# A change to a kernel

A Trainium2 kernel in raw Bass. Each change is traced through the code before it is run; then its result is given, and at the end why.

## The inputs

From the reference program:

~~~python
D_MODEL = 1024
BATCH = 1
SEQ = 256
DEPTH = 2
HEAD_DIM = 64
N_Q_HEADS = 8
N_KV_HEADS = 2
GQA_GROUP = N_Q_HEADS // N_KV_HEADS
ATTN_WIDTH = N_Q_HEADS * HEAD_DIM
KV_WIDTH = N_KV_HEADS * HEAD_DIM
QKV_COLS = ATTN_WIDTH + 2 * KV_WIDTH
CONV_WIDTH = D_MODEL - ATTN_WIDTH
IN_COLS = QKV_COLS + 3 * CONV_WIDTH
D_FF = 2752
BLOCK = 128
WINDOW = 128
N_BUCKETS = 32
MAX_DISTANCE = 128
GRID_W = 64
ROPE_THETA = 10000.0
SHORT_K = 3
HYENA_EMB = 33
HYENA_FILTER_WIDTH = 64
HYENA_MIN_DECAY = math.log(1e-2) / 0.3
HYENA_MAX_DECAY = math.log(1e-2) / 1.5
EPS = 1e-6
NEG_INF = -1e30
N_EVEN = (DEPTH + 1) // 2
N_ODD = DEPTH // 2
N_HEADS = D_MODEL // HEAD_DIM
A_HEADS = N_HEADS // 2
A_BRANCHES = ((128, 1), (512, 4), (2048, 16))
B_HEADS = N_HEADS - A_HEADS
B_Q_RANK = D_MODEL // 4
IDX_HEADS = 8
IDX_DIM = 32
TOPK_MAX = 256
C_HEADS = N_HEADS
C_KV_HEADS = C_HEADS // 8
C_WINDOW = 128
D_FF_2 = 2816
NUM_BUCKETS = 32
MAX_DISTANCE_2 = 2048
N_EVEN_2 = (DEPTH + 1) // 2
def setup_inputs(seed=0):
    out = dict(first_inputs(seed))
    for name, value in second_inputs(seed + 1).items():
        if name != "x":
            out[name + "_2"] = value
    return out
def setup_inputs(seed=0):
    import zlib
    import numpy as np
    out = dict(_drawn_inputs(seed))
    spreads = {}
    factors = {'rel_table': 2.869,
     'a_qk_g': 8.0,
     'a_sink': 8.0,
     'b_conv_b': 5.644,
     'c_qk_g': 8.0,
     'd_conv_b': 3.372,
     'd_f_b1': 3.349,
     'd_f_b2': 3.477,
     'd_f_b3': 3.146,
     'd_f_freq': 4.665,
     'final_g_2': 2.867,
     'hyb_cq_g_2': 4.24,
     'swa_sinks_2': 4.274}
    for name, (base, spread) in spreads.items():
        noise = np.random.default_rng([zlib.crc32(name.encode()), seed]).standard_normal(out[name].shape)
        drawn = base * np.exp(spread * noise) if base else spread * noise
        out[name] = __import__('jax').numpy.asarray(drawn.astype(out[name].dtype))
    for name, factor in factors.items():
        out[name] = (out[name] * factor).astype(out[name].dtype)
    return out
~~~

## The kernel

This version passes the check below. Parts that the changes do not touch are left out, as marked.

~~~python
import math
from contextlib import ExitStack
import numpy as np
import concourse.bass as bass
from concourse import mybir
F32 = mybir.dt.float32
BF16 = mybir.dt.bfloat16
ALU = mybir.AluOpType
ACT = mybir.ActivationFunctionType
AX = mybir.AxisListType
P = 128
D = 1024
KD = D // P
S = 256
TT = S // P
NFF = 22
# ... lines 17 to 20 left out
TAKEN = -3e38
SCALE = HD ** -0.5
# ... lines 23 to 26 left out
MODR = 4
AHEAD = 2
LOOPS = 5
PER = 4
NMOD = 18
MOD0 = 3
# ... lines 33 to 48 left out
CST_AT, CST_W = offsets(CST)
CST0_AT, CST0_W = offsets(CST0)
STAGES = [("ffn", 66), ("ab", 26), ("ffn", 66), ("ffn", 66), ("cd", 26), ("ffn", 66),
          ("ffn", 66), ("hy", 33), ("ffn", 66), ("ffn", 66), ("sw", 18), ("ffn", 66)]
FIRST = []
# ... lines 54 to 59 left out
    if kind in ("ab", "cd"):
# ... lines 61 to 67 left out
MIXERS = {
# ... lines 69 to 72 left out
    "sw": dict(chunks=10, values={9}, heads=attention_heads("sw")),
}
def build(nc, stream, wmod, par, cst, cst0, xT, out):
    scratch = nc.dram_tensor("bias_rows", (4, 16, 512), F32)
    with ExitStack() as ctx:
        def sb(name, shape, dt=F32):
            return ctx.enter_context(nc.sbuf_tensor(name, shape, dt))
        def sem(name):
            return ctx.enter_context(nc.semaphore(name))
        land = sb("land", [P, LAND, 3, D])
        ring_hi = sb("ring_hi", [P, RING, 3, D], BF16)
        ring_lo = sb("ring_lo", [P, RING, 3, D], BF16)
        modw = sb("modw", [P, MODR, D])
        macc = sb("macc", [P, D])
        x = sb("x", [P, KD, S])
        sq = sb("sq", [P, KD, S])
        proj = sb("proj", [P, 23, S])
        h_hi = sb("h_hi", [P, KD, S], BF16)
        h_lo = sb("h_lo", [P, KD, S], BF16)
        a_hi = sb("a_hi", [P, 2, S], BF16)
        a_lo = sb("a_lo", [P, 2, S], BF16)
        cq_hi = sb("cq_hi", [P, 2, S], BF16)
        cq_lo = sb("cq_lo", [P, 2, S], BF16)
        qb = sb("qb", [P, 4, S])
        biasT = sb("biasT", [P, 16, 384])
        par_s = sb("par_s", [P, PAR_W])
        cst_s = sb("cst_s", [P, CST_W])
        modT = sb("modT", [P, NMOD, KD])
        ada = sb("ada", [P, 3, KD])
        cond = sb("cond", [P, KD])
        rs = sb("rs", [P, S])
        sig = sb("sig", [P, 2, S])
        act_in = sb("act_in", [P, 2, S])
        prob = sb("prob", [P, 2, TT, S])
        probT = sb("probT", [P, 2, TT * S])
        mx = sb("mx", [P, 2, TT])
        nbias = sb("nbias", [P, 2, TT])
        den = sb("den", [P, 2, TT])
        esink = sb("esink", [P, 2, TT])
        KR = sb("KR", [P, TT, 512])
        KI = sb("KI", [P, TT, 512])
        msk = sb("msk", [P, TT, S])
# ... lines 115 to 120 stand in the diff
        zc = qb
        neg_sink = sb("neg_sink", [P, 24])
        spare = proj[:].rearrange("p c s -> p (c s)")
        f_rows = spare[0:16, 0:2048].rearrange("h (s j) -> h s j", s=4)
        f_taps = spare[:, 2816:4864].rearrange("p (d t c) -> p d t c", d=2, t=TT)
        f_sq = sq[:].rearrange("p k s -> p (k s)").rearrange("p (j c) -> p j c", j=4)
# ... lines 127 to 135 left out
        sqh = sq
# ... lines 137 to 140 left out
        acc = ctx.enter_context(nc.psum_tensor("acc", [P, 4 * 512], F32))
        pw = [ctx.enter_context(nc.psum_tensor(f"pw{i}", [P, 512], F32)) for i in range(2)]
# ... lines 143 to 147 left out
        def pa(name, i=0, w=1, rows=P):
            o, _ = PAR_AT[name]
            return par_s[0:rows, o + i:o + i + w]
        def cs(name, i=0, w=None, rows=P):
            o, full = CST_AT[name]
            return cst_s[0:rows, o + i:o + i + (full if w is None else w)]
        def c0(name, i=0, w=None, rows=P):
            o, full = CST0_AT[name]
            return cst0_s[0:rows, o + i:o + i + (full if w is None else w)]
        accv = acc[:].rearrange("p (k s) -> p k s", s=S)
        land_load = [sem(f"land_load{i}") for i in range(LAND)]
        hi_ready, lo_ready = sem("hi_ready"), sem("lo_ready")
        triple_used = sem("triple_used")
        mod_load = [sem(f"mod_load{i}") for i in range(MODR)]
        mod_used = sem("mod_used")
        mod_mm = sem("mod_mm")
        mod_done = sem("mod_done")
        par_in, cst_in, cst0_in, x_in = sem("par_in"), sem("cst_in"), sem("cst0_in"), sem("x_in")
        zeros_set = sem("zeros_set")
# ... lines 167 to 177 stand in the diff
        scores_ready, nb_ready, exp_done, p_ready = sem("scores_ready"), sem("nb_ready"), sem("exp_done"), sem("p_ready")
        pT_ready, ptb_ready, pv_done, o_evac = sem("pT_ready"), sem("ptb_ready"), sem("pv_done"), sem("o_evac")
        dve_step = sem("dve_step")
        recip_ready, root_ready = sem("recip_ready"), sem("root_ready")
        out_saved = sem("out_saved")
        ffn_no, proj_no, head_no = {}, {}, {}
        nf = np_ = nh = 0
        for i, (kind, _) in enumerate(STAGES):
            if kind == "ffn":
                ffn_no[i] = nf
# ... lines 188 to 192 left out
        NSTAGE = len(STAGES)
        STAGE_OF = {kind: i for i, (kind, _) in enumerate(STAGES)}
        AFTER = [FIRST[i] + -(-blocks // 3) for i, (_, blocks) in enumerate(STAGES)]
        BIAS_IN = {"ab": 16, "hy": 48, "sw": 64}
        ROOT = {"filter": 1}
        for i, (kind, _) in enumerate(STAGES):
            ROOT["norm", i] = len(ROOT) + 1
# ... lines 200 to 206 stand in the diff
        @block.sync
# ... lines 208 to 215 stand in the diff
                src = wmod[g, k] if isinstance(g, int) else wmod[bass.ds(g, 1), k].rearrange("a p n -> p (a n)")
                sp.dma_start(modw[:, k % MODR, :], src).then_inc(mod_load[k % MODR], 16)
            def load_triple(t, slot):
                if not isinstance(t, int) or t >= LAND:
                    sp.wait_ge(lo_ready, t * 3 - 3 * (LAND - 1))
                src = stream[t] if isinstance(t, int) else stream[bass.ds(t, 1)].rearrange("a p n -> p (a n)")
                sp.dma_start(land[:, slot].rearrange("p b n -> p (b n)"), src).then_inc(land_load[slot], 16)
# ... lines 223 to 228 stand in the diff
                if kind != "ffn":
                    for t in range(FIRST[i] + AHEAD, AFTER[i] + AHEAD):
                        load_triple(t, t % LAND)
# ... lines 232 to 243 stand in the diff
                    steps(0)
                with sp.Fori(0, LOOPS - first - last) as it:
                    steps(it + 1 if first else it)
                if last:
                    steps(LOOPS - 1)
                if not last:
                    load_triple(AFTER[i] - 1 + AHEAD, (AFTER[i] - 1 + AHEAD) % LAND)
            sp.wait_ge(affine_ready, KD * (NSTAGE + 1))
            sp.dma_start(out, h).then_inc(out_saved, 16)
            sp.wait_ge(out_saved, 16)
        @block.gpsimd
        def _(pool):
# ... lines 256 to 260 left out
            for sets, before in (([(0, 0, 8)], None), ([(1, 0, 8), (2, 8, 8)], "cd"), ([(3, 0, 16)], "hy")):
                if before is None:
                    pool.wait_ge(filt_mm, 5)
                    pool.wait_ge(filt_dve, 4)
# ... lines 265 to 272 left out
        def _(pe):
            mm = nc.tensor.matmul
            def await_triple(t, blocks=3, it=None):
                n = 3 * t + blocks
                pe.wait_ge(lo_ready, n if it is None else it * (3 * PER) + n)
            def product(o, lhs, rhs, start, stop):
                mm(o, lhs[0], rhs[0], start=start, stop=False, skip_group_check=True)
                mm(o, lhs[0], rhs[1], start=False, stop=False, skip_group_check=True)
                return mm(o, lhs[1], rhs[0], start=False, stop=stop, skip_group_check=True)
            def weights(t, b, i, j, n=P):
# ... lines 283 to 295 stand in the diff
                pe.wait_ge(filt_act, 3)
                pe.wait_ge(rows_ready, 4)
                for d in range(2):
# ... lines 299 to 305 stand in the diff
                m.then_inc(filt_mm, 1)
                pe.wait_ge(filt_dve, 5)
                spectrum(f_sum, f_dif).then_inc(filt_mm, 1)
            def spectrum(a, b):
                for c, src in enumerate((a, b)):
                    for jt in range(TT):
                        for tt in range(TT):
                            m = mm(acc[:, (2 * c + jt) * 512:(2 * c + jt + 1) * 512],
                                   cs("CS"[c], tt * 256 + jt * P, P), src[:, tt, :], start=(tt == 0), stop=(tt == TT - 1))
                return m
            def mod_sum(g):
                pe.wait_ge(mod_used, (g + 1) * KD)
                if not isinstance(g, int) or g:
                    pe.wait_ge(mod_done, g)
                for j in range(KD):
                    m = mm(pmod[:, j:j + 1], macc[:, j * P:(j + 1) * P], cs("ones", 0, 1), start=True, stop=True)
                m.then_inc(mod_mm, 1)
            def sumsq(n):
                for k in range(KD):
                    pe.wait_ge(sq_ready, KD * n + k + 1)
                    m = mm(pssq[:, 0:S], cs("ones"), sq[:, k, :], start=(k == 0), stop=(k == KD - 1))
                m.then_inc(ssq_ready, 1)
            def ffn(i):
                f0, t0 = ffn_no[i] * NFF, FIRST[i]
                def up(j, it=None):
                    off = (it or 0) * PER if it is None or isinstance(it, int) else it * PER
# ... lines 332 to 334 left out
                    for b in range(2):
                        if b:
                            await_triple(t0 + j, 2, it)
                        for k in range(KD):
                            if j == 0 and b == 0:
                                pe.wait_ge(h_ready, KD * i + k + 1)
# ... lines 341 to 343 left out
                def down(j, it=None):
                    off = (it or 0) * PER if it is None or isinstance(it, int) else it * PER
                    pe.wait_ge(act_ready, off + (f0 + j + 1))
                    await_triple(t0 + j, 3, it)
# ... lines 348 to 353 stand in the diff
                       skip_group_check=True)
                up(0)
                def steps(it):
                    for s in range(PER):
                        up(1 + s, it)
                        if s == PER - 1 and with_mod(i):
                            mod_sum(it + (MOD0 + LOOPS * ffn_no[i]))
                        down(s, it)
                if i == 0:
                    steps(0)
                    with pe.Fori(0, LOOPS - 1) as it:
                        steps(it + 1)
                else:
                    with pe.Fori(0, LOOPS) as it:
                        steps(it)
                up(NFF - 1)
                down(NFF - 2)
                down(NFF - 1)
            def project(i, kind):
                n0, m0 = proj_no[i], MIXERS[kind]
                for c in range(m0["chunks"]):
# ... lines 375 to 379 left out
                    def first_of_next():
                        if c and c % 3 == 0:
                            m.then_inc(triple_used, 1)
# ... lines 383 to 389 left out
                    else:
                        for k in range(KD):
                            if c == 0:
                                pe.wait_ge(h_ready, KD * i + k + 1)
# ... lines 394 to 398 left out
            def attention(i, kind):
# ... lines 400 to 405 left out
                def scores(n):
                    qc, a, kc, vc, bias, masked, _, oc = heads[n]
# ... lines 408 to 413 left out
                    for tt in range(TT):
                        o = pw[g % 2][:, tt * S:(tt + 1) * S]
                        m = mm(o, src[64 * a:64 * a + 64, qc, tt * P:(tt + 1) * P], proj[64 * a:64 * a + 64, kc, :],
                               start=(tt == 0), stop=(bias is None), skip_group_check=True)
                        if bias is not None:
                            m = mm(o, cs("anti"), biasT[:, bias, (1 - tt) * P:(1 - tt) * P + S], start=False,
                                   stop=not masked, skip_group_check=True)
                        if masked:
                            m = mm(o, cs("ident"), msk[:, tt, :], start=False, stop=True, skip_group_check=True)
                    m.then_inc(scores_ready, 1)
                def turn(n):
# ... lines 425 to 428 left out
                    for kt in range(TT):
                        for tt in range(TT):
                            o = (g % 2) * 512 + kt * S + tt * P
                            m = nc.tensor.transpose(acc[:, o:o + P], prob[:, g % 2, tt, kt * P:(kt + 1) * P], cs("ident"))
                    m.then_inc(pT_ready, 1)
                def values(n):
                    qc, a, kc, vc, bias, masked, _, oc = heads[n]
# ... lines 436 to 451 left out
            def project_out(i, kind):
                lead = STAGES[i][1] - KD
                pe.wait_ge(o_evac, (head_no[i] + len(MIXERS[kind]["heads"])) // 2)
                for j in range(KD):
                    c = lead + j
                    t = FIRST[i] + c // 3
                    await_triple(t, c % 3 + 1)
# ... lines 459 to 464 stand in the diff
                pe.wait_ge(mix_dve, step)
                for c in range(5):
                    m = mm(accv[:, c, :], cs("blk"), sqh[:, c, :], start=(c % 2 == 0), stop=True, skip_group_check=True)
                    if c == 0:
                        m.then_inc(triple_used, 1)
                m.then_inc(mix_mm, 1)
            def long_conv():
                pe.wait_ge(mix_dve, 4)
                for tt in range(TT):
                    for ct in range(4):
                        o = tt * 512 + ct * P
                        m = nc.tensor.transpose(acc[:, o:o + P], zc[:, ct, tt * P:(tt + 1) * P], cs("ident"))
# ... lines 477 to 480 left out
                for ct in range(4):
                    o = pw[ct // 2][:, (ct % 2) * S:(ct % 2 + 1) * S]
                    for n, (src, tab) in enumerate(((YR, "Ci"), (YN, "Si"))):
                        for jt in range(TT):
                            m = mm(o, src[:, jt, ct * P:(ct + 1) * P], cs(tab, jt * S, S),
# ... lines 486 to 488 left out
            def indexer(i):
                pe.wait_ge(mix_dve, 6)
                for k in range(2):
                    m = mm(accv[:, 0, :], cs("ones"), sqh[:, k, :], start=(k == 0), stop=(k == 1))
# ... lines 493 to 500 left out
                m.then_inc(triple_used, 1)
# ... lines 502 to 511 left out
                for r in range(4):
                    tt, hc = r // 2, r % 2
                    pe.wait_ge(mix_act, 2 + r)
                    for b in range(4):
# ... lines 516 to 524 stand in the diff
                if kind == "ffn":
                    ffn(i)
                    continue
                project(i, kind)
                if kind == "ab":
                    head_norms(1)
                if kind == "cd":
                    head_norms(2)
                    pe.wait_ge(mix_dve, 3)
                    for c in range(5):
                        m = mm(accv[:, c, :], cs("rot"), proj[:, c, :], start=(c % 2 == 0), stop=True, skip_group_check=True)
# ... lines 536 to 541 left out
            sumsq(NSTAGE)
        @block.scalar
        def _(act):
            fn = nc.scalar.activation
            act.wait_ge(par_in, 16)
            fn(cond[:], pa("cT", 0, KD), ACT.Silu).then_inc(cond_done, 1)
            for which, n in enumerate((8, 8, 8, 16)):
                act.wait_ge(filt_mm, which + 1)
                fn(f_rows[0:n, which, :], acc[0:n, which * 512:(which + 1) * 512], ACT.Copy, scale=8.0).then_inc(rows_ready, 1)
            for l in range(3):
                act.wait_ge(filt_dve, l + 1)
                fn(fh(l), ft(0), ACT.Sin).then_inc(filt_act, 1)
            def root(what, t):
# ... lines 555 to 565 stand in the diff
                if static and t >= NT:
                    return
                act.wait_ge(land_load[t % LAND], 16 * (t // LAND + 1) if static else it * (16 * PER // LAND) + 16 * (t // LAND + 1))
                if not static or t >= RING:
                    act.wait_ge(triple_used, t - RING + 1 if static else it * PER + (t - RING + 1))
                for b in range(3):
                    fn(ring_hi[:, t % RING, b, :], land[:, t % LAND, b, :], ACT.Copy).then_inc(hi_ready, 1)
            def silu(f, j, it=None):
                off = 0 if it is None else it * PER
                act.wait_ge(gu_ready, off + (f * NFF + j + 1))
                fn(sig[:, j % 2, :], pw[j % 2][:, 0:S], ACT.Silu).then_inc(silu_done, 1)
                act.wait_ge(gated_ready, off + (f * NFF + j + 1))
                fn(a_hi[:, j % 2, :], act_in[:, j % 2, :], ACT.Copy).then_inc(a_hi_ready, 1)
# ... lines 579 to 581 left out
            for i, (kind, blocks) in enumerate(STAGES):
                norm(i)
                if kind == "ffn":
                    def steps(it):
                        for s in range(PER):
                            silu(ffn_no[i], 1 + s, it)
                    silu(ffn_no[i], 0)
                    first, last = int(i == 0), int(i == NSTAGE - 1)
                    if first:
                        steps(0)
                    with act.Fori(0, LOOPS - first - last) as it:
                        steps(it + 1 if first else it)
                    if last:
                        steps(LOOPS - 1)
                    silu(ffn_no[i], NFF - 1)
                    continue
                for c in range(MIXERS[kind]["chunks"]):
                    if c % 3 == 0:
                        split_high(FIRST[i] + c // 3 + AHEAD)
                    act.wait_ge(proj_mm, proj_no[i] + c + 1)
# ... lines 602 to 612 stand in the diff
                    fn(widx[:].rearrange("p t e -> p (t e)"), pssq[:, 0:16], ACT.Copy, scale=IDX_SCALE).then_inc(mix_act, 1)
                    for r in range(4):
                        act.wait_ge(mix_mm, 9 + r)
                        if r >= 2:
                            act.wait_ge(mix_dve, 8 + r - 2)
                        fn(relu[:, r % 2], acc[:].rearrange("p (b s) -> p b s", b=4)[:, :, 0:S], ACT.Relu).then_inc(mix_act, 1)
                for t in range(FIRST[i] + c // 3 + AHEAD + 1, AFTER[i]):
                    split_high(t)
                heads = MIXERS[kind]["heads"]
                for n in range(len(heads) + 1):
                    g = head_no[i] + n
                    if n < len(heads):
# ... lines 625 to 628 left out
                        for tt in range(TT):
                            ins = fn(prob[:, g % 2, tt, :], pw[g % 2][:, tt * S:(tt + 1) * S], ACT.Exp, scale=SCALE,
                                     bias=nbias[:, g % 2, tt:tt + 1], accum_out=den[:, g % 2, tt:tt + 1])
                        if sink is not None:
                            ins = fn(esink[:, g % 2, :], nbias[:, g % 2, :], ACT.Exp, bias=sink_col(sink))
                        ins.then_inc(exp_done, 1)
                    if n >= 1:
# ... lines 636 to 639 left out
                        fn(probT[:, b, :], acc[:, b * 512:(b + 1) * 512], ACT.Copy).then_inc(ptb_ready, 1)
                for t in range(AFTER[i], AFTER[i] + AHEAD):
                    split_high(t)
            norm(NSTAGE)
        @block.vector
        def _(dve):
            v = nc.vector
            steps = [0]
            def done(ins):
                steps[0] += 1
                ins.then_inc(dve_step, 1)
                dve.wait_ge(dve_step, steps[0])
            def rsqrt(what, dst, src, scale):
                done(v.tensor_scalar(dst, src, scale, EPS, ALU.mult, ALU.add))
# ... lines 654 to 656 left out
            done(v.tensor_scalar(neg_sink[:], par_s[:, PAR_AT["sinkA"][0]:PAR_AT["sinkA"][0] + 24], -1.0, None, ALU.mult))
            def filter_network():
                for l in range(3):
                    dve.wait_ge(filt_mm, 5 + l)
                    done(v.tensor_scalar(ft(0), pw[0][0:64, 0:S], pa("fb", l, 1, 64), pa("ff", 0, 1, 64), ALU.add, ALU.mult))
                    done(v.tensor_scalar(ft(1), ft(0), 1 / (2 * math.pi), MAGIC, ALU.mult, ALU.add))
                    done(v.tensor_scalar(ft(1), ft(1), MAGIC, None, ALU.subtract))
# ... lines 664 to 669 stand in the diff
                        dve.wait_ge(filt_mm, 8 + 2 * d + tt)
                        ins = v.tensor_tensor(f_taps[:, d, tt, :], acc[:, (2 * d + tt) * 512:(2 * d + tt + 1) * 512],
                                              c0("decay", tt * 512, 512), ALU.mult)
                done(ins)
                done(v.memset(f_taps[0:1, 1, 0, :], 0.0))
                taps = f_taps.rearrange("p d t c -> p (d t) c")
# ... lines 676 to 681 stand in the diff
                for jt in range(TT):
                    v.tensor_tensor(KR[:, jt, :], acc[:, jt * 512:(jt + 1) * 512], norm_c, ALU.mult)
                    ins = v.tensor_tensor(KI[:, jt, :], acc[:, (2 + jt) * 512:(3 + jt) * 512], norm_c, ALU.mult)
                done(ins)
            def mod_block(g, k):
                dve.wait_ge(mod_load[k % MODR], g * (16 * KD // MODR) + 16 * (k // MODR + 1))
                if k == 0:
                    ins = v.tensor_scalar(macc[:], modw[:, 0, :], cond[:, 0:1], None, ALU.mult)
                else:
                    dve.wait_ge(mod_used, g * KD + k)
                    ins = v.scalar_tensor_tensor(macc[:], modw[:, k % MODR, :], cond[:, k:k + 1], macc[:], ALU.mult, ALU.add)
                ins.then_inc(mod_used, 1)
            def mod_finish(g):
                dve.wait_ge(mod_mm, g + 1)
                o = PAR_AT["bmod"][0]
                if isinstance(g, int):
                    dst, bias = modT[:, g, :], par_s[:, o + g * KD:o + (g + 1) * KD]
                else:
                    dst = modT[:, bass.ds(g, 1), :].rearrange("p a k -> p (a k)")
# ... lines 701 to 732 stand in the diff
                if static and t >= NT:
                    return
                for b in range(3):
                    n = 3 * t + b + 1
                    dve.wait_ge(hi_ready, n if static else it * (3 * PER) + n)
                    v.tensor_tensor(ring_lo[:, t % RING, b, :], land[:, t % LAND, b, :], ring_hi[:, t % RING, b, :],
                                    ALU.subtract).then_inc(lo_ready, 1)
            def split_output(c, n):
                done(v.tensor_copy(h_hi[:, c:c + n, :], sq[:, c:c + n, :]))
                done(v.tensor_tensor(h_lo[:, c:c + n, :], sq[:, c:c + n, :], h_hi[:, c:c + n, :], ALU.subtract))
            def residual(i):
# ... lines 744 to 751 stand in the diff
                f0, t0 = ffn_no[i] * NFF, FIRST[i]
                def gated(j, it=None):
                    off = (it or 0) * PER if it is None or isinstance(it, int) else it * PER
                    dve.wait_ge(silu_done, off + (f0 + j + 1))
                    if t0 + j > 1 or not isinstance(off, int):
                        dve.wait_ge(triple_used, off + (t0 + j - 1))
                    v.tensor_tensor(act_in[:, j % 2, :], sig[:, j % 2, :], pw[j % 2][:, S:2 * S], ALU.mult).then_inc(gated_ready, 1)
                    dve.wait_ge(a_hi_ready, off + (f0 + j + 1))
                    v.tensor_tensor(a_lo[:, j % 2, :], act_in[:, j % 2, :], a_hi[:, j % 2, :], ALU.subtract).then_inc(act_ready, 1)
                    split_low(t0 + j + AHEAD, it)
# ... lines 762 to 773 stand in the diff
                with dve.Fori(0, LOOPS - first - last) as it:
                    steps(it + 1 if first else it)
                if last:
                    steps(LOOPS - 1)
                gated(NFF - 1)
            def head_norms(i, kind, step):
# ... lines 780 to 785 left out
                v.scalar_tensor_tensor(proj[:, 0:4, :], proj[:, 0:4, :], pa(g, 0), r[:, 0:4, :], ALU.mult, ALU.mult)
                return v.scalar_tensor_tensor(proj[:, 4, :], proj[:, 4, :], pa(g, 1), r[:, 4, :], ALU.mult, ALU.mult)
            def rope():
                dve.wait_ge(mix_mm, 3)
                for c in range(5):
                    v.tensor_tensor(sqh[:, c, :], accv[:, c, :], cs("sin"), ALU.mult)
                    ins = v.tensor_tensor(proj[:, c, :], proj[:, c, :], cs("cos"), ALU.mult)
                done(ins)
                v.tensor_tensor(proj[:, 0:5, :], proj[:, 0:5, :], sqh[:, 0:5, :], ALU.add).then_inc(qk_ready, 1)
            def short_conv(dst, src, w, b, n):
                for c in range(n):
                    ins = v.tensor_scalar(dst[:, c, :], src[:, c, :], pa(w, n + c), pa(b, c), ALU.mult, ALU.add)
                done(ins)
                for c in range(n):
                    ins = v.scalar_tensor_tensor(dst[:, c, 1:S], src[:, c, 0:S - 1], pa(w, c), dst[:, c, 1:S], ALU.mult, ALU.add)
                done(ins)
                for c in range(n):
                    ins = v.scalar_tensor_tensor(dst[:, c, 0:S - 1], src[:, c, 1:S], pa(w, 2 * n + c), dst[:, c, 0:S - 1],
                                                 ALU.mult, ALU.add)
                done(ins)
            def gated_conv(i):
                dve.wait_ge(proj_evac, proj_no[i] + 18)
                done(v.tensor_tensor(zc[:], proj[:, 10:14, :], proj[:, 14:18, :], ALU.mult))
                short_conv(sq[:, 4:8, :], zc, "bcw", "bcb", 4)
                done(v.tensor_tensor(sq[:, 4:8, :], sq[:, 4:8, :], proj[:, 6:10, :], ALU.mult))
                split_output(4, 4)
            def hyena(i):
# ... lines 813 to 823 left out
                v.tensor_tensor(YN, YN, ytmp, ALU.subtract).then_inc(mix_dve, 1)
                dve.wait_ge(mix_mm, 6)
                for c in range(4):
                    ins = v.scalar_tensor_tensor(sq[:, 4 + c, :], zc[:, c, :], pa("skip", c),
                                                 pw[c // 2][:, (c % 2) * S:(c % 2 + 1) * S], ALU.mult, ALU.add)
                ins.then_inc(qk_ready, 1)
# ... lines 830 to 832 left out
            def topk(i):
# ... lines 834 to 837 left out
                for k in range(2):
                    ins = v.scalar_tensor_tensor(sqh[:, k, :], proj[:, 12 + k, :], pa("hcq", k), rs[:], ALU.mult, ALU.mult)
                done(ins)
                done(v.tensor_copy(cq_hi[:], sqh[:, 0:2, :]))
                v.tensor_tensor(cq_lo[:], sqh[:, 0:2, :], cq_hi[:], ALU.subtract).then_inc(mix_dve, 1)
                done(v.tensor_copy(msk[:].rearrange("p t s -> p (t s)"), cs("causal")))
                for r in range(4):
                    tt, hc = r // 2, r % 2
                    dve.wait_ge(mix_act, 3 + r)
                    for b in range(4):
                        ins = v.scalar_tensor_tensor(msk[:, tt, :], relu[:, r % 2, b, :], widx[:, tt, 4 * hc + b:4 * hc + b + 1],
# ... lines 849 to 851 left out
                    ins.then_inc(mix_dve, 1)
                    dve.wait_ge(mix_dve, 8 + r)
                for n in range(TOPK // 8):
                    for tt in range(TT):
                        ins = v.max(top8[:, tt, :], msk[:, tt, :])
                    done(ins)
                    for tt in range(TT):
                        ins = v.match_replace(msk[:, tt, :], top8[:, tt, :], msk[:, tt, :], TAKEN)
                    done(ins)
                v.tensor_scalar(msk[:], msk[:], 0.5 * TAKEN, 8 * NEG, ALU.is_gt, ALU.mult).then_inc(mask_ready, 1)
            def attention(i, kind):
                heads = MIXERS[kind]["heads"]
                def row_max(n):
# ... lines 865 to 867 left out
                    done(v.tensor_reduce(mx[:, b, :], pw[b][:].rearrange("p (t s) -> p t s", s=S), AX.X, ALU.max))
                    if sink is None:
                        ins = v.tensor_scalar(nbias[:, b, :], mx[:, b, :], -SCALE, None, ALU.mult)
                    else:
                        ins = v.tensor_scalar(nbias[:, b, :], mx[:, b, :], -SCALE, neg_sink[:, sink:sink + 1], ALU.mult, ALU.min)
                    ins.then_inc(nb_ready, 1)
                def normalise(n):
# ... lines 875 to 877 left out
                    if sink is not None:
                        done(v.tensor_tensor(den[:, b, :], den[:, b, :], esink[:, b, :], ALU.add))
                    done(v.reciprocal(den[:, b, :], den[:, b, :]))
                    for tt in range(TT):
                        ins = v.tensor_scalar(prob[:, b, tt, :], prob[:, b, tt, :], den[:, b, tt:tt + 1], None, ALU.mult)
                    ins.then_inc(p_ready, 1)
                for n in range(len(heads) + 3):
# ... lines 885 to 889 left out
                    if m >= 1 and m % 2 == 1 and m < len(heads):
                        g = head_no[i] + m
                        dve.wait_ge(pv_done, g + 1)
                        o = 1024 + (g // 2 % 2) * 512
# ... lines 894 to 907 stand in the diff
                norm(i)
                if kind == "ffn":
                    ffn(i)
                else:
# ... lines 912 to 923 left out
                    for t in range(FIRST[i] + early + AHEAD, AFTER[i]):
                        split_low(t)
                    attention(i, kind)
                    for t in range(AFTER[i], AFTER[i] + AHEAD):
                        split_low(t)
                residual(i)
            norm(NSTAGE)
def _constants():
    f = np.float32
    cst = np.zeros((P, CST_W), f)
# ... lines 934 to 937 left out
    put(cst, CST_AT, "ident", np.eye(P, dtype=f))
    put(cst, CST_AT, "anti", np.eye(P, dtype=f)[::-1])
    put(cst, CST_AT, "ones", np.ones((P, P), f))
    put(cst, CST_AT, "blk", np.kron(np.eye(2, dtype=f), np.ones((HD, HD), f)))
# ... lines 942 to 944 left out
    put(cst, CST_AT, "rot", rot)
# ... lines 946 to 970 left out
    both = np.where(rel > 0, 16, 0) + bucket(np.abs(rel), 8, 16, 128 / 8)
# ... lines 972 to 1022 left out
def _stream(a):
# ... lines 1024 to 1029 left out
    def ffn(t, w1, w3, w2):
# ... lines 1031 to 1045 left out
    for i, (kind, _) in enumerate(STAGES):
# ... lines 1047 to 1052 left out
        if kind in ("ab", "cd"):
# ... lines 1054 to 1075 left out
def kernel(**inputs):
# ... lines 1077 to 1079 left out
    cst, cst0 = _constants()
    wmod = np.ascontiguousarray(a["w_mod"].reshape(2, KD, P, 9, D).transpose(0, 3, 1, 2, 4)).reshape(NMOD, KD, P, D)
    arrays = dict(
        stream=_stream(a), wmod=wmod, par=_params(a), cst=cst, cst0=cst0,
        xT=np.ascontiguousarray(a["x"][0].T.reshape(KD, P, S).transpose(1, 0, 2)),
# ... lines 1085 to 1092 left out
~~~

## The check

Each version is built for the chip and then run in the instruction-level simulator with its race detector on. The run must end, and the outputs must be finite and agree with the reference within bounds. A version can fail by a data race, a semaphore race, a deadlock, NaN or inf, wrong values, a read of memory that it has not written, or a refusal by the build. The simulator fills memory that was never written with NaN and refuses most reads of bytes that still belong to an earlier tile.

## Change 1, to the kernel above

~~~diff
--- before.py
+++ after.py
@@ -115,6 +115,7 @@
         zeros = sb("zeros", [P, 512], BF16)
         top8 = sb("top8", [P, 2, 8])
         widx = sb("widx", [P, TT, 8])
+        warmed = sb("warmed", [1, 1])
         h = proj[:, 0:KD, :]
         cst0_s = biasT[:].rearrange("p h c -> p (h c)")[:, 0:CST0_W]
         wide = biasT[:].rearrange("p h c -> p (h c)")
@@ -167,11 +168,11 @@
         cond_done = sem("cond_done")
         filt_mm, filt_dve, filt_act = sem("filt_mm"), sem("filt_dve"), sem("filt_act")
         rows_ready, rows_saved, bias_in = sem("rows_ready"), sem("rows_saved"), sem("bias_in")
-        sq_ready, ssq_ready, xn_ready = sem("sq_ready"), sem("ssq_ready"), sem("xn_ready")
+        sq_ready, ssq_ready = sem("sq_ready"), sem("ssq_ready")
         affine_ready, h_hi_ready, h_ready = sem("affine_ready"), sem("h_hi_ready"), sem("h_ready")
         gu_ready, silu_done, gated_ready = sem("gu_ready"), sem("silu_done"), sem("gated_ready")
         a_hi_ready, act_ready = sem("a_hi_ready"), sem("act_ready")
-        x_updated = sem("x_updated")
+        x_updated, acc_done = sem("x_updated"), sem("acc_done")
         proj_mm, proj_evac = sem("proj_mm"), sem("proj_evac")
         mix_mm, mix_dve, mix_act = sem("mix_mm"), sem("mix_dve"), sem("mix_act")
         qk_ready, mask_ready = sem("qk_ready"), sem("mask_ready")
@@ -200,7 +201,7 @@
             if kind in ("ab", "cd", "hy"):
                 ROOT[kind] = len(ROOT) + 1
         ROOT["norm", NSTAGE] = len(ROOT) + 1
-        MOD_STEP = [(0, 1, 2), (3, 4, 5), (6, 7), ()]
+        MOD_STEP = [(0, 1), (2, 3), (4, 5), (6, 7)]
         def with_mod(i):
             return ffn_no[i] * LOOPS + MOD0 < NMOD
         block = ctx.enter_context(nc.Block())
@@ -208,8 +209,6 @@
         def _(sp):
             sp.dma_start(par_s[:], par).then_inc(par_in, 16)
             sp.dma_start(cst0_s, cst0).then_inc(cst0_in, 16)
-            sp.dma_start(cst_s[:], cst).then_inc(cst_in, 16)
-            sp.dma_start(x[:], xT).then_inc(x_in, 16)
             def load_mod(g, k):
                 if not isinstance(g, int) or g * KD + k >= MODR:
                     sp.wait_ge(mod_used, g * KD + (k - MODR + 1))
@@ -223,6 +222,10 @@
             for g in range(MOD0):
                 for k in range(KD):
                     load_mod(g, k)
+                if g == 0:
+                    sp.dma_start(cst_s[:], cst).then_inc(cst_in, 16)
+                if g == 1:
+                    sp.dma_start(x[:], xT).then_inc(x_in, 16)
             for t in range(AHEAD):
                 load_triple(t, t % LAND)
             for i, (kind, blocks) in enumerate(STAGES):
@@ -232,12 +235,12 @@
                     continue
                 def steps(it):
                     for s in range(PER):
+                        if with_mod(i):
+                            for k in MOD_STEP[s]:
+                                load_mod(it + (MOD0 + LOOPS * ffn_no[i]), k)
                         t = FIRST[i] + 1 + s + AHEAD
                         if not isinstance(it, int) or it * PER + t < NT:
                             load_triple(it * PER + t, t % LAND)
-                        if with_mod(i):
-                            for k in MOD_STEP[s]:
-                                load_mod(it + (MOD0 + LOOPS * ffn_no[i]), k)
                 load_triple(FIRST[i] + AHEAD, (FIRST[i] + AHEAD) % LAND)
                 first, last = int(i == 0), int(i == NSTAGE - 1)
                 if first:
@@ -283,13 +286,14 @@
                 return [r[:, t % RING, b, i * n + j.start:i * n + j.stop] for r in (ring_hi, ring_lo)]
             def hidden(k, j=slice(0, S)):
                 return [h_hi[:, k, j], h_lo[:, k, j]]
-            def filter_network():
+            def filter_start():
                 pe.wait_ge(par_in, 16)
                 pe.wait_ge(cst0_in, 16)
                 for i, (tab, o, n) in enumerate((("tab1", 0, 8), ("tab2", 0, 8), ("tab2", 8, 8), ("tab2", 0, 16))):
                     mm(acc[0:n, i * 512:(i + 1) * 512], pa(tab, o, n, 33), c0("oh", i * 512, 512, 33),
                        start=True, stop=True).then_inc(filt_mm, 1)
                 mm(pw[0][0:64, 0:S], pa("fw1", 0, 64, 33), c0("zT", rows=33), start=True, stop=True).then_inc(filt_mm, 1)
+            def filter_network():
                 for l, w in ((1, "fw2"), (2, "fw3")):
                     pe.wait_ge(filt_act, l)
                     mm(pw[0][0:64, 0:S], pa(w, 0, 64, 64), fh(l - 1), start=True, stop=True).then_inc(filt_mm, 1)
@@ -299,7 +303,7 @@
                     for tt in range(TT):
                         mm(acc[:, (2 * d + tt) * 512:(2 * d + tt + 1) * 512], fh(2)[:, tt * P:(tt + 1) * P],
                            pa("fw4", d * 512, 512, 64), start=True, stop=True).then_inc(filt_mm, 1)
-                pe.wait_ge(cst_in, 16)
+            def filter_spectrum():
                 pe.wait_ge(filt_dve, 4)
                 for j in range(4):
                     m = mm(pssq[:], cs("ones"), f_sq[:, j, :], start=(j == 0), stop=(j == 3))
@@ -348,6 +352,8 @@
                     for k in range(KD):
                         m = product(accv[:, k, :], weights(t0 + j, 2, k, slice(0, P)), [a_hi[:, j % 2, :], a_lo[:, j % 2, :]],
                                     start=False, stop=(it is None and j == NFF - 1))
+                        if j == NFF - 1 and k in (2, 4, 6):
+                            m.then_inc(acc_done, 1)
                     m.then_inc(triple_used, 1)
                 for b in range(4):
                     mm(acc[:, b * 512:(b + 1) * 512], zeros[:, 0:P], zeros[:], start=True, stop=False,
@@ -459,6 +465,8 @@
                     for k in range(KD):
                         m = product(accv[:, j, :], weights(t, c % 3, k, slice(0, P)), hidden(k),
                                     start=(k == 0 and j % 2 == 0), stop=(k == KD - 1))
+                        if k == 0 and j in (2, 4, 6):
+                            m.then_inc(acc_done, 1)
                     if c % 3 == 2 or j == KD - 1:
                         m.then_inc(triple_used, 1)
             def head_norms(step):
@@ -516,9 +524,14 @@
                         m = mm(acc[:, b * 512:b * 512 + S], proj[32 * b:32 * b + 32, 12 + hc, tt * P:(tt + 1) * P],
                                proj[32 * b:32 * b + 32, 22, :], start=True, stop=True)
                     m.then_inc(mix_mm, 1)
-            filter_network()
+            filter_start()
+            pe.wait_ge(cst_in, 16)
             for g in range(MOD0):
                 mod_sum(g)
+                if g == 0:
+                    filter_network()
+                if g == 1:
+                    filter_spectrum()
             pe.wait_ge(zeros_set, 1)
             for i, (kind, blocks) in enumerate(STAGES):
                 sumsq(i)
@@ -555,11 +568,26 @@
                 act.wait_ge(recip_ready, ROOT[what])
                 fn(t, t, ACT.Sqrt).then_inc(root_ready, 1)
             root("filter", norm_c)
+            act.wait_ge(cst_in, 16)
+            def warm(func):
+                fn(warmed[:], cs("ones", 0, 1, rows=1), func)
             def norm(n):
+                warm(ACT.Sqrt)
+                for k in range(KD):
+                    act.wait_ge(x_updated if n else x_in, KD * (n - 1) + k + 1 if n else 16)
+                    fn(sq[:, k, :], x[:, k, :], ACT.Square).then_inc(sq_ready, 1)
                 root(("norm", n), rs[:])
+                if n < NSTAGE:
+                    kind = STAGES[n][0]
+                    if kind in ("ffn", "sw"):
+                        warm(ACT.Silu if kind == "ffn" else ACT.Exp)
                 for k in range(KD if n < NSTAGE else 0):
                     act.wait_ge(affine_ready, KD * n + k + 1)
-                    fn(h_hi[:, k, :], h[:, k, :], ACT.Copy).then_inc(h_hi_ready, 1)
+                    if n < 6:
+                        ins = fn(h_hi[:, k, :], h[:, k, :], ACT.Identity, bias=modT[:, 3 * n, k:k + 1])
+                    else:
+                        ins = fn(h_hi[:, k, :], h[:, k, :], ACT.Copy)
+                    ins.then_inc(h_hi_ready, 1)
             def split_high(t, it=None):
                 static = it is None or isinstance(it, int)
                 t = t + (it or 0) * PER if static else t
@@ -602,11 +630,13 @@
                     fn(proj[:, c, :], pw[c % 2][:, 0:S], ACT.Copy).then_inc(proj_evac, 1)
                 if kind in ("ab", "cd"):
                     root(kind, sqh[:, 0:5, :])
+                    warm(ACT.Exp)
                 if kind == "cd":
                     act.wait_ge(mix_mm, 4)
                     fn(ztok.rearrange("p t c -> p (t c)"), acc[:, 0:1024], ACT.Copy).then_inc(mix_act, 1)
                 if kind == "hy":
                     root("hy", rs[:])
+                    warm(ACT.Exp)
                     act.wait_ge(mix_mm, 8)
                     fn(qb[:].rearrange("p c s -> p (c s)"), acc[:, 1024:2048], ACT.Copy)
                     fn(proj[:, 12:14, :].rearrange("p c s -> p (c s)"), acc[:, 0:512], ACT.Copy)
@@ -664,6 +694,7 @@
                     done(v.scalar_tensor_tensor(ft(2), ft(1), -TWO_PI_HI, ft(0), ALU.mult, ALU.add))
                     done(v.scalar_tensor_tensor(ft(2), ft(1), -TWO_PI_LO, ft(2), ALU.mult, ALU.add))
                     v.tensor_scalar(ft(0), ft(2), 3.1415925, -3.1415925, ALU.min, ALU.max).then_inc(filt_dve, 1)
+            def filter_taps():
                 dve.wait_ge(cst0_in, 16)
                 for d in range(2):
                     for tt in range(TT):
@@ -676,6 +707,7 @@
                 v.tensor_tensor(f_sq, taps, taps, ALU.mult).then_inc(filt_dve, 1)
                 v.tensor_tensor(f_sum, f_taps[:, 0], f_taps[:, 1], ALU.add)
                 v.tensor_tensor(f_dif, f_taps[:, 1], f_taps[:, 0], ALU.subtract).then_inc(filt_dve, 1)
+            def filter_spectrum():
                 dve.wait_ge(filt_mm, 12)
                 rsqrt("filter", norm_c, pssq[:], 1.0)
                 dve.wait_ge(filt_mm, 13)
@@ -701,32 +733,27 @@
                     bias = par_s[:, bass.ds(g * KD + o, KD)]
                 v.tensor_tensor(dst, pmod[:, 0:KD], bias, ALU.add).then_inc(mod_done, 1)
             def norm(n):
+                if n < 6:
+                    dve.wait_ge(mod_done, 3 * n + 2)
+                    done(v.scalar_tensor_tensor(ada[:, 0, :], modT[:, 3 * n + 1, :], 1.0, pa("ng1", n * KD, KD), ALU.add, ALU.mult))
                 if n == 0:
                     dve.wait_ge(x_in, 16)
                     dve.wait_ge(rows_saved, 64)
-                for k in range(KD):
-                    if n:
-                        dve.wait_ge(x_updated, KD * (n - 1) + k + 1)
-                    v.tensor_tensor(sq[:, k, :], x[:, k, :], x[:, k, :], ALU.mult).then_inc(sq_ready, 1)
-                if n < 6:
-                    dve.wait_ge(mod_done, 3 * n + 2)
-                    v.scalar_tensor_tensor(ada[:, 0, :], modT[:, 3 * n + 1, :], 1.0, pa("ng1", n * KD, KD), ALU.add, ALU.mult)
-                    v.tensor_copy(ada[:, 1, :], modT[:, 3 * n, :])
                 dve.wait_ge(ssq_ready, n + 1)
                 rsqrt(("norm", n), rs[:], pssq[:, 0:S], 1.0 / D)
-                for k in range(KD):
-                    v.tensor_tensor(h[:, k, :], x[:, k, :], rs[:], ALU.mult).then_inc(xn_ready, 1)
-                for k in range(KD):
-                    dve.wait_ge(xn_ready, KD * n + k + 1)
-                    if n < 6:
-                        ins = v.tensor_scalar(h[:, k, :], h[:, k, :], ada[:, 0, k:k + 1], ada[:, 1, k:k + 1], ALU.mult, ALU.add)
-                    else:
-                        g = pa("ng2", (n - 6) * KD + k) if n < NSTAGE else pa("fg", k)
-                        ins = v.tensor_scalar(h[:, k, :], h[:, k, :], g, None, ALU.mult)
-                    ins.then_inc(affine_ready, 1)
-                for k in range(KD if n < NSTAGE else 0):
-                    dve.wait_ge(h_hi_ready, KD * n + k + 1)
-                    v.tensor_tensor(h_lo[:, k, :], h[:, k, :], h_hi[:, k, :], ALU.subtract).then_inc(h_ready, 1)
+                for k in range(KD + 2):
+                    if k < KD:
+                        g = ada[:, 0, k:k + 1] if n < 6 else pa("ng2", (n - 6) * KD + k) if n < NSTAGE else pa("fg", k)
+                        v.scalar_tensor_tensor(h[:, k, :], x[:, k, :], g, rs[:], ALU.mult, ALU.mult).then_inc(affine_ready, 1)
+                    if k >= 2 and n < NSTAGE:
+                        c = k - 2
+                        dve.wait_ge(h_hi_ready, KD * n + c + 1)
+                        if n < 6:
+                            ins = v.scalar_tensor_tensor(h_lo[:, c, :], h[:, c, :], modT[:, 3 * n, c:c + 1], h_hi[:, c, :],
+                                                         ALU.add, ALU.subtract)
+                        else:
+                            ins = v.tensor_tensor(h_lo[:, c, :], h[:, c, :], h_hi[:, c, :], ALU.subtract)
+                        ins.then_inc(h_ready, 1)
             def split_low(t, it=None):
                 static = it is None or isinstance(it, int)
                 t = t + (it or 0) * PER if static else t
@@ -744,8 +771,11 @@
                 if i < 6:
                     dve.wait_ge(mod_done, 3 * i + 3)
                     done(v.tensor_scalar(ada[:, 2, :], modT[:, 3 * i + 2, :], 1.0 if i % 3 == 1 else 0.5, None, ALU.mult))
-                dve.wait_ge(triple_used, AFTER[i])
                 for k in range(KD):
+                    if k % 2 == 0 and k < KD - 2:
+                        dve.wait_ge(acc_done, 3 * i + k // 2 + 1)
+                    elif k == KD - 2:
+                        dve.wait_ge(triple_used, AFTER[i])
                     gate = ada[:, 2, k:k + 1] if i < 6 else (1.0 if i % 3 == 1 else 0.5)
                     v.scalar_tensor_tensor(x[:, k, :], accv[:, k, :], gate, x[:, k, :], ALU.mult, ALU.add).then_inc(x_updated, 1)
             def ffn(i):
@@ -762,12 +792,12 @@
                 gated(0)
                 def steps(it):
                     for s in range(PER):
-                        gated(1 + s, it)
                         if with_mod(i):
                             for k in MOD_STEP[s]:
                                 mod_block(it + (MOD0 + LOOPS * ffn_no[i]), k)
-                            if s == PER - 1:
-                                mod_finish(it + (MOD0 + LOOPS * ffn_no[i]))
+                        gated(1 + s, it)
+                        if with_mod(i) and s == PER - 1:
+                            mod_finish(it + (MOD0 + LOOPS * ffn_no[i]))
                 first, last = int(i == 0), int(i == NSTAGE - 1)
                 if first:
                     steps(0)
@@ -894,14 +924,12 @@
                         oc = heads[m][7]
                         done(v.tensor_copy(h_hi[:, oc, :], acc[:, o:o + S]))
                         v.tensor_tensor(h_lo[:, oc, :], acc[:, o:o + S], h_hi[:, oc, :], ALU.subtract).then_inc(o_evac, 1)
-            filter_network()
             dve.wait_ge(cond_done, 1)
             for g in range(MOD0):
-                if g:
-                    dve.wait_ge(mod_mm, g)
                 for k in range(KD):
                     mod_block(g, k)
                 mod_finish(g)
+                (filter_network, filter_taps, filter_spectrum)[g]()
             for t in range(AHEAD):
                 split_low(t)
             for i, (kind, blocks) in enumerate(STAGES):
~~~

### Trace

1. Hunks in order.
- `warmed` [1,1] is new in SBUF.
- `xn_ready` goes and `acc_done` comes.
- `MOD_STEP` is regrouped into pairs.
- SP issues the `cst` load after g=0 and the `x` load after g=1. In `steps`, `load_mod` now precedes `load_triple`.
- The PE filter is split in three and interleaved with `mod_sum(0..2)`, with `cst_in` awaited before `mod_sum(0)`.
- `down` and `project_out` add `acc_done` increments at k or j = 2, 4, 6.
- ACT gains the `cst_in` wait, `warm`, the squares (`sq`, `sq_ready`), and Identity with bias `modT`.
- DVE's filter is split. `norm` loses the squares and fuses scale and rs. `residual` waits on `acc_done`. Mod blocks precede `gated`. The startup wait on `mod_mm` is removed.

2. Startup, SP side: can the late `cst` load deadlock? `load_mod(0,4..7)` wait for `mod_used` 1..4. DVE gives these once `cond_done` is 1, which needs only `par_in`. The `cst` load is then issued, so PE passes `cst_in`, and `mod_sum(0)` waits for `mod_used` 8. `load_mod(1,4)` waits for 9, after DVE's `filter_network`; that needs `filt_mm` 5..7, and PE provides 6 and 7 after `mod_sum(0)`. The x load follows g=1. No cycle appears.

3. Startup, PE and DVE counts. PE: filt_mm 1..5, mod_sum(0), filt_mm 6..11, mod_sum(1), 12, 13, mod_sum(2). DVE: mod 0, filt_dve 1..3, mod 1, filt_dve 4 and 5, mod 2, then waits 12 and 13. `mod_finish(1)` needs `mod_mm` 2, behind PE's taps, which need `filt_act` 3 and `rows_ready` 4, both from ACT. `mod_finish(2)` needs `mod_mm` 3, behind filt_mm 13, which needs filt_dve 5, already given. Every count is reachable.

4. The removed `dve.wait_ge(mod_mm, g)` protected `macc` from being overwritten at k=0. `mod_finish(g-1)` waits for `mod_mm` >= g earlier on the same queue, so the protection remains.

5. `MOD_STEP` in the loops. For s=2, `load_mod(g,4)` waits for 8g+1 and k=5 for 8g+2; DVE reaches both at s=0. For s=3, k=6 and 7 wait for 8g+3 and 8g+4, from s=1. For s=0 and 1 the waits are at most 8g, the previous group. At s=3 DVE runs blocks 6 and 7, then `gated(4)`, then `mod_finish`; PE runs `up(4)`, then `mod_sum`. Both queues advance. Slot k%4 is refilled only after its block was used, so no two loads share a `mod_load` count.

6. `acc_done`: each stage gives 3, so 3i+1..3i+3 fit. accv k=2 is in bank 1, so its increment follows the completion of k=0,1 in bank 0; matmuls complete in program order. DVE reads bank 0 while PE is in bank 1 or later. Banks 1 and 2 follow likewise with k=4 and k=6. Bank 3 waits for `triple_used` AFTER[i]. In `project_out`, the k=0 product of j=2 follows all of j=0,1. Can PE overwrite `acc` too soon for stage i+1? There `sumsq(i+1)` needs all eight squares, each after `x_updated`, so DVE's reads are finished.

7. New `norm` on ACT and DVE. `h` is x·g·rs, `h_hi` is h + modT[3n], and `h_lo` is (h + modT) − h_hi. The values match the old formula. DVE waits for `mod_done` 3n+2 before the first `affine_ready`, so ACT's read of modT is covered. At k=2 DVE waits for h_hi_ready 1, after affine_ready 1 was given. The last trip is k=9, c=7. Final h has 13·8 = 104 `affine_ready` counts, what SP awaits. The scalar operands are [P,1] fp32, which the engines accept.

8. `warmed`: its input is `cs("ones")` on one row, after ACT's `cst_in` wait. Nothing reads `warmed`, and between two successive writes ACT waits on a count (`recip_ready`, `gated_ready` or `pT_ready`) that follows the earlier one. It adds four bytes of data.

9. The squares moved to ACT. What did DVE's squares order? They came after DVE's `filter_network`, including the `KR`/`KI` products that read all four banks of `acc`. Thus `sq_ready` told PE those reads were issued earlier on DVE and finished. At n>0 ACT's `x_updated` wait replaces this. At n=0 ACT waits only for `x_in`.

10. Follow n=0. DVE `filter_spectrum`: wait filt_mm 12, `rsqrt("filter", norm_c, pssq...)`, wait filt_mm 13, then four `tensor_tensor` reads of `acc[:, jt * 512:...]` and `acc[:, (2 + jt) * 512:...]`. ACT: `root` waits for `recip_ready` 1, takes Sqrt and gives `root_ready`, then `cst_in`, `x_in` 16 and eight squares. `recip_ready` comes before the KR/KI reads, so ACT's squares have no edge from them. `pssq` itself is safe, as its read precedes `recip_ready`.

11. PE after `mod_sum(2)`: `zeros_set` 1, then `sumsq(0)` with `sq_ready` 1..8, then `ffn(0)`. Its first issued instructions are `for b in range(4): mm(acc[:, b * 512:(b + 1) * 512], zeros[:, 0:P], zeros[:], start=True...`. `h_ready` is awaited only inside `up(0)`, after them. Does another wait order DVE's reads? `mod_sum(2)` needs `mod_used` 24 and `mod_done` 2, both before DVE's `filter_spectrum`. ssq_ready is PE's own increment. The setter of `zeros_set` is not printed; it fills the constant `zeros` and has no visible link to KR/KI. Nothing shown closes the question.

12. PE's start matmuls on banks 0..3 and DVE's KR/KI reads of those banks are therefore unordered. ACT's initial splits may delay PE in time, yet they wait for `land_load`, not for DVE. The Trainium skill's PSUM page says such a bank must be guarded with a semaphore, since the hardware does not arbitrate; an overlap raises a collision and gives wrong data.

13. Whether `norm_c` shares `sq` is in left-out lines and is not used here. Weighing: steps 2 to 8 close. The missing edge of steps 9 to 12 exists on every schedule, and the race detector is expected to report `acc` at the start of stage 0, before any value comparison.

Verdict before the run: it fails with a data race (chance of passing: 8 in 100).

### Result

The version failed with a data race.

~~~text
PsumBankConflict: PSUM bank conflict (core 0): PE WRITE(acc) and the earlier DVE READ(acc) both use PSUM bank 0, partitions 0-31, and nothing orders them: the earlier instruction is DVE instruction #57 and engine PE is only synchronized with DVE instructions through #56.
Prior Instruction I-11504 : DVE TensorTensor wait:S[filt_mm]>=13 out=[dt.float32@KR_set:[[1024, 128], [1, 512]]] in=[dt.float32@acc_set:[[2048, 128], [1, 512]], dt.float32@sig_set:[[512, 128], [1, 512]]] op=AluOpType.mult 
Current Instruction I-989 :  PE Matmult out=[dt.float32@acc_set:[[2048, 128], [1, 512]]] in=[dt.bfloat16@zeros_set:[[512, 128], [1, 512]], dt.bfloat16@zeros_set:[[512, 128], [1, 128]]] start_tensor_calc=True stop_tensor_calc=False tile_size=(128, 128) tile_position=(0, 0) 
~~~

## Trying a fix

Steps 9 to 12 found this. DVE #57 is the `KR` read of `acc` bank 0, after `filt_mm` 13; PE, synchronized through DVE #56, starts the `zeros` matmul. One count after the last `KI` read, awaited before stage 0, covers all four banks and leaves the squares on ACT.

~~~diff
--- before.py
+++ after.py
@@ -534,4 +534,5 @@
                     filter_spectrum()
             pe.wait_ge(zeros_set, 1)
+            pe.wait_ge(filt_dve, 6)
             for i, (kind, blocks) in enumerate(STAGES):
                 sumsq(i)
@@ -715,5 +716,6 @@
                     v.tensor_tensor(KR[:, jt, :], acc[:, jt * 512:(jt + 1) * 512], norm_c, ALU.mult)
                     ins = v.tensor_tensor(KI[:, jt, :], acc[:, (2 + jt) * 512:(3 + jt) * 512], norm_c, ALU.mult)
-                done(ins)
+                ins.then_inc(filt_dve, 1)
+                dve.wait_ge(filt_dve, 6)
             def mod_block(g, k):
                 dve.wait_ge(mod_load[k % MODR], g * (16 * KD // MODR) + 16 * (k // MODR + 1))
~~~

The layers give `filt_dve` 1 to 3 and the taps 4 and 5, so 6 marks the last `KI` read; the earlier reads precede it on DVE. PE has already given `filt_mm` 13 and `mod_mm` 3, and ACT's root waits only on `recip_ready`, so no cycle forms. DVE keeps its own wait, and the generated `dve_step` counts adjust. The remaining risk is a second race hidden by this one, perhaps in aliases on left-out lines. Chance of passing: 85 in 100.

The patched version passed the check.

The run confirms that the sixth `filt_dve` count, awaited by PE, orders the products before the zeros matmuls; the patched version was not run on a chip. The patch cures the fault. Its wait stands before `sumsq(0)`, which writes `pssq` and not `acc`, so it gives up that overlap with the products; directly before the zeros matmuls, for stage 0 alone, would do. The squares stay on ACT.

## Why change 1 failed

The message and the Trainium skill's PSUM page give the rule: a semaphore must order a TensorE write and a VectorE read of one bank and quadrant. Before the change DVE's mod blocks and `mod_finish` followed the products (`mod_used` and `mod_done`, awaited by `mod_sum`), and so did its squares (`sq_ready`, awaited by `sumsq`). On a chip an overlap raises a collision, and `KR` and `KI` may take wrong values.

The trace in hindsight. The forecast was right; steps 9 to 12 decided it. Step 9 is incomplete: it names the edge through the squares but not the older `mod_used` and `mod_done` edges, which were lost when the products moved behind the last mod group.

Step 11 rested on the unprinted setter of `zeros_set`; the message settles that it gives no such order. Step 13 left the home of `norm_c` open; the message shows `sig_set` as that operand. The passing patched version supports the closed steps 2 to 8 in the simulator.

To carry over. When start-up work is moved past later phases, or a producer's increments go to another engine, list every semaphore that carried the old engine's PSUM reads to the next writer of those banks. Check that one increment still follows the last read and is awaited before the first write, directly or through a chain of waits on other engines, including zeroing matmuls issued ahead of the usual wait.
